# A change to a kernel

A Trainium2 kernel in Tile. Each change is traced through the code before it is run; then its result is given, and at the end why.

## The inputs

From the reference program:

~~~python
D_MODEL = 1024
BATCH = 1
SEQ = 128
DEPTH = 2
DEC_BATCH = 1
DEC_SEQ = 512
PAST_LEN = 256
GRID_W = 64
HEAD_DIM = 64
MIX_WIDTH = D_MODEL
DIFF_WIDTH = MIX_WIDTH // 2
GQA_WIDTH = MIX_WIDTH - DIFF_WIDTH
DIFF_HEADS = DIFF_WIDTH // (2 * HEAD_DIM)
GQA_Q_HEADS = GQA_WIDTH // HEAD_DIM
GQA_KV_HEADS = 2
GQA_REP = GQA_Q_HEADS // GQA_KV_HEADS
DIFF_QK_COLS = 2 * DIFF_HEADS * HEAD_DIM
DIFF_V_COLS = DIFF_HEADS * 2 * HEAD_DIM
GQA_Q_COLS = GQA_Q_HEADS * HEAD_DIM
GQA_KV_COLS = GQA_KV_HEADS * HEAD_DIM
IN_COLS = 2 * DIFF_QK_COLS + DIFF_V_COLS + GQA_Q_COLS + 2 * GQA_KV_COLS
IN_SPLITS = (DIFF_QK_COLS,
             2 * DIFF_QK_COLS,
             2 * DIFF_QK_COLS + DIFF_V_COLS,
             2 * DIFF_QK_COLS + DIFF_V_COLS + GQA_Q_COLS,
             2 * DIFF_QK_COLS + DIFF_V_COLS + GQA_Q_COLS + GQA_KV_COLS)
FFN_HIDDEN = ((8 * D_MODEL + 3 * 256 - 1) // (3 * 256)) * 256
Q_BLOCK = 128
ROPE_THETA = 10000.0
EPS = 1e-6
~~~

The reference program's inputs, by name, type and shape:

~~~text
x_prompt: float32 [1, 128, 1024]
x_sample: float32 [1, 512, 1024]
cache_diff_k: float32 [1, 2, 256, 4, 2, 64]
cache_diff_v: float32 [1, 2, 256, 4, 128]
cache_gqa_k: float32 [1, 2, 256, 2, 64]
cache_gqa_v: float32 [1, 2, 256, 2, 64]
c: float32 [1, 1024]
c_ctx: float32 [1024]
w_mod: float32 [2, 1024, 6144]
b_mod: float32 [2, 6144]
norm_attn: float32 [2, 1024]
w_in: float32 [2, 1024, 2304]
q_norm_a: float32 [2, 64]
k_norm_a: float32 [2, 64]
lambda_q1: float32 [2, 64]
lambda_k1: float32 [2, 64]
lambda_q2: float32 [2, 64]
lambda_k2: float32 [2, 64]
subln: float32 [2, 128]
q_norm_b: float32 [2, 64]
k_norm_b: float32 [2, 64]
w_out: float32 [2, 1024, 1024]
norm_ffn: float32 [2, 1024]
w_gate_up: float32 [2, 1024, 5632]
w_down: float32 [2, 2816, 1024]
~~~

## The kernel

This version passes the check below. Lines that stand in the diff are not repeated here, as marked.

~~~python
import math
import numpy as np
import concourse.bacc as bacc
import concourse.bass as bass
import concourse.tile as tile
from concourse import mybir
from concourse.bass_utils import run_bass_kernel_spmd
from concourse.masks import make_identity
F32 = mybir.dt.float32
F32R = mybir.dt.float32r
I32 = mybir.dt.int32
AF = mybir.ActivationFunctionType
ALU = mybir.AluOpType
AX = mybir.AxisListType
PSUM = bass.MemoryType.PSUM
P = 128
D = 1024
KC = D // P
DEPTH = 2
SEQ = 128
DEC = 512
NT = SEQ + DEC
NTILE = NT // P
PAST = 256
HID = 2816
GRID_W = 64
HD = 64
EPS = 1e-6
HALF = NT // 2
NKEY = DEC + SEQ + PAST
CTX0 = DEC
OLD0 = DEC + SEQ
PARTS = (8, 8, 6)
class Net:
    def __init__(self, nc, tc, ins, outs, pools):
        self.nc, self.tc, self.ins, self.outs = nc, tc, ins, outs
        self.sb, self.ps = pools
        self.flip = 0
# ... lines 39 to 49 stand in the diff
        if bias is None:
            nc.scalar.activation(hi, src, AF.Copy)
            nc.vector.tensor_tensor(lo, src, hi.bitcast(F32), ALU.subtract)
        else:
            nc.scalar.activation(hi, src, AF.Identity, bias=bias)
            nc.vector.scalar_tensor_tensor(lo, src, bias, hi.bitcast(F32), ALU.add, ALU.subtract)
    def rsqrt(self, out, src, scale, n):
        v = self.nc.vector
        a = self.t([P, 32], "rs_a", bufs=2)[:, :n]
        b = self.t([P, 32], "rs_b", bufs=2)[:, :n]
        c = self.t([P, 32], "rs_c", bufs=2)[:, :n]
        v.tensor_scalar(a, src, scale, EPS, ALU.mult, ALU.add)
        v.tensor_scalar(b.bitcast(I32), a.bitcast(I32), 1, None, ALU.logical_shift_right)
        v.tensor_scalar(c.bitcast(I32), b.bitcast(I32), -1, 0x5F3759DF, ALU.mult, ALU.add)
        for i in range(3):
            v.scalar_tensor_tensor(b, c, -0.5, a, ALU.mult, ALU.mult)
            v.tensor_tensor(b, b, c, ALU.mult)
            v.scalar_tensor_tensor(out if i == 2 else c, b, 1.5, c, ALU.add, ALU.mult)
    def setup(self):
        nc, ins = self.nc, self.ins
        self.ident = self.t([P, P], "ident")
        make_identity(nc, self.ident)
        self.ones = self.t([P, 1], "ones")
        nc.vector.memset(self.ones, 1.0)
        self.rope = self.t([P, 4, 2 * HD], "rope")
        self.rows = []
        for l in range(DEPTH):
            r = self.t([P, P], "rows", bufs=2)
            nc.vector.memset(r, 0.0)
            nc.sync.dma_start(r[0:48], ins["b_mod"][l].rearrange("(r c) -> r c", c=P))
            nc.sync.dma_start(r[48:56], ins["norm_attn"][l].rearrange("(r c) -> r c", c=P))
            nc.sync.dma_start(r[56:64], ins["norm_ffn"][l].rearrange("(r c) -> r c", c=P))
            nc.sync.dma_start(r[64:65], ins["subln"][l:l + 1])
            if l == 0:
                nc.sync.dma_start(r[72:80], ins["c"].rearrange("o (r c) -> (o r) c", c=P))
                nc.sync.dma_start(r[80:88], ins["c_ctx"].rearrange("(r c) -> r c", c=P))
            self.rows.append(r)
        self.vec, self.modT = [], []
        for l in range(DEPTH):
            pt = self.mm()
            nc.tensor.transpose(pt[:, 0:P], self.rows[l], self.ident)
            v = self.t([P, 96], "vec", bufs=2)
            nc.vector.tensor_copy(v, pt[:, 0:96])
            self.vec.append(v)
            self.modT.append(self.t([P, 48, 2], "modT", bufs=2))
        self.cT = self.t([P, KC, 32], "cT")
        nc.vector.memset(self.cT, 0.0)
        nc.scalar.activation(self.cT[:, :, 0], self.vec[0][:, 72:80], AF.Silu)
        nc.scalar.activation(self.cT[:, :, 1], self.vec[0][:, 80:88], AF.Silu)
    def setup_layers(self):
        nc, ins = self.nc, self.ins
        nc.sync.dma_start(self.rope, ins["rope"].rearrange("(t p) d -> p t d", p=P))
        self.gain, self.nlam = [], []
        for l in range(DEPTH):
            g = self.t([P, 4, HD], "gain", bufs=2)
            for i, n in enumerate(("q_norm_a", "k_norm_a", "q_norm_b", "k_norm_b")):
                nc.sync.dma_start(g[:, i], ins[n][l].partition_broadcast(P))
            lv = self.t([P, 4, HD], "P", bufs=3)
            for i, n in enumerate(("lambda_q1", "lambda_q2", "lambda_k1", "lambda_k2")):
                nc.sync.dma_start(lv[:, i], ins[n][l].partition_broadcast(P))
            for i in (0, 2):
                nc.vector.tensor_scalar(g[:, i], g[:, i], HD ** -0.5, None, ALU.mult)
            self.gain.append(g)
            s = self.t([P, 2], "lams", bufs=1)
            nc.vector.tensor_tensor(lv[:, 0:2], lv[:, 0:2], lv[:, 2:4], ALU.mult)
            nc.vector.tensor_reduce(s, lv[:, 0:2], AX.X, ALU.add)
            nc.scalar.activation(s, s, AF.Exp)
            lam = self.t([P, 1], "lam", bufs=2)
            init = 0.8 - 0.6 * math.exp(-0.3 * l)
            nc.vector.scalar_tensor_tensor(lam, s[:, 0:1], init, s[:, 1:2], ALU.add, ALU.subtract)
            self.nlam.append(lam)
            nc.vector.tensor_scalar(self.vec[l][:, 64:65], self.vec[l][:, 64:65], 1.0 - init, None, ALU.mult)
    def load_x(self):
        nc, ins = self.nc, self.ins
        self.xT = [self.t([P, NT], f"x{k}") for k in range(KC)]
        halves = {}
        for h in range(2):
            for t in range(NTILE):
                xt = self.t([P, 512], f"k{h * NTILE + t}")
                src = ins["x_prompt"][0] if t == 0 else ins["x_sample"][0, (t - 1) * P:t * P]
                nc.sync.dma_start(xt, src[:, h * 512:(h + 1) * 512])
# ... lines 131 to 152 stand in the diff
        for i in range(4):
            nc.tensor.transpose(pt[:, i * P:(i + 1) * P], m[:, i * P:(i + 1) * P], self.ident)
        for c in range(2):
            src = pt.rearrange("p (i j c) -> p j i c", i=4, j=4)[:, :, :, c]
# ... lines 157 to 162 stand in the diff
        self.ssq = self.t([P, NT], "PT", bufs=2)
    def stat_add(self, k):
        nc = self.nc
        if k == 0:
            nc.scalar.activation(self.ssq, self.xT[0], AF.Square)
        else:
            sq = self.t([P, NT], "P", bufs=3)
            nc.scalar.activation(sq, self.xT[k], AF.Square)
            nc.vector.tensor_tensor(self.ssq, self.ssq, sq, ALU.add)
    def scale_vec(self, l, which):
        nc = self.nc
        a = self.t([P, KC, 2], "A", bufs=2)
        off = 48 if which == 0 else 56
        mo = 8 if which == 0 else 32
        for c in range(2):
            nc.vector.scalar_tensor_tensor(a[:, :, c], self.modT[l][:, mo:mo + KC, c], 1.0,
                                           self.vec[l][:, off:off + KC], ALU.add, ALU.mult)
        return a
    def norm(self, l, which):
        nc = self.nc
        a = self.scale_vec(l, which)
        sh = 0 if which == 0 else 3
        st = self.mm()
        for t in range(NTILE):
# ... lines 187 to 193 stand in the diff
        hi = [self.t([P, NT], f"hi{k}", F32R) for k in range(KC)]
        lo = [self.t([P, NT], f"lo{k}", F32R) for k in range(KC)]
        segs = ((0, P, 1), (P, HALF, 0), (HALF, NT, 0))
        for s, e, c in segs:
            for k in range(KC):
                tmp = self.t([P, NT], "Q", bufs=6)[:, 0:e - s]
                nc.vector.scalar_tensor_tensor(tmp, self.xT[k][:, s:e], a[:, k, c:c + 1], rb[:, s:e],
                                               ALU.mult, ALU.mult)
                self.split(hi[k][:, s:e], lo[k][:, s:e], tmp, bias=self.m(l, sh, k, c))
        return hi, lo
    def wstream(self):
        ins = self.ins
        specs = []
        def rows(w):
            return lambda c0, n: lambda raw: [(raw[:, :, 0:n], w[:, c0:c0 + n].rearrange("(k p) c -> p k c", p=P))]
        for l in range(DEPTH):
            w = ins["w_in"][l]
            for b in self.blocks:
                c0 = b[1]
                key = ("in", l, c0)
                if b[0] == "qb":
                    r0 = b[2]
                    def load(raw, w=w, r0=r0):
                        out = []
                        for r in range(2):
                            for g in range(2):
                                c = 1536 + g * 256 + (r0 + r) * HD
                                out.append((raw[:, :, (2 * r + g) * HD:(2 * r + g + 1) * HD],
                                            w[:, c:c + HD].rearrange("(k p) c -> p k c", p=P)))
                        return out
                else:
                    load = rows(w)(c0, 256)
                for i in range(2):
                    specs.append((key, KC, load, (slice(4 * i, 4 * i + 4), slice(0, 256)), [4, 256]))
            w = ins["w_out"][l]
            for c0 in range(0, D, 256):
                def load(raw, w=w, c0=c0):
                    out = [(raw[:, 0:4, :], w[0:512, c0:c0 + 256].rearrange("(k p) c -> p k c", p=P))]
                    for g in range(2):
                        out.append((raw[g * 64:(g + 1) * 64, 4:8, :],
                                    w[512 + g * 256:512 + (g + 1) * 256, c0:c0 + 256].rearrange("(r p) c -> p r c", p=HD)))
                    return out
                for i in range(2):
                    specs.append((("out", l, c0), KC, load, (slice(0, KC), slice(i * P, (i + 1) * P)), [KC, P]))
            j0 = 0
            for n in PARTS:
                w = ins["w_gate_up"][l]
                for j in range(j0, j0 + n, 2):
                    for i in range(2):
                        for u in range(2):
                            c0 = u * HID + j * P
                            specs.append((("gu", l, c0), KC, rows(w)(c0, 256),
                                          (slice(0, KC), slice(i * P, (i + 1) * P)), [KC, P]))
                w = ins["w_down"][l][j0 * P:(j0 + n) * P]
                for c0 in range(0, D, 256):
                    for i in range(2):
                        specs.append((("dn", l, j0, c0), n, rows(w)(c0, 256),
                                      (slice(0, n), slice(i * P, (i + 1) * P)), [n, P]))
                j0 += n
        self.specs = specs
        self.raws, self.wt, self.pos, self.prepped, self.loaded = {}, {}, 0, 0, 0
    def w_load(self, upto):
        while self.loaded < min(upto, len(self.specs)):
            key, n, load, sl, shape = self.specs[self.loaded]
            if key not in self.raws:
                raw = self.t([P, 2048], "raw", bufs=2)
                v = raw.rearrange("p (k c) -> p k c", c=256)[:, 0:n]
                for dst, src in load(v):
                    self.nc.sync.dma_start(dst, src)
                self.raws[key] = v
            self.loaded += 1
    def w_prep(self, upto):
        upto = min(upto, len(self.specs))
        while self.prepped < upto:
            i = self.prepped
            self.w_load(i + 1)
            key, n, load, sl, shape = self.specs[i]
            src = self.raws[key][:, sl[0], sl[1]]
            hi = self.t([P, 1024], "whi", F32R, bufs=4).rearrange("p (k c) -> p k c", c=shape[1])[:, 0:shape[0]]
            lo = self.t([P, 1024], "wlo", F32R, bufs=4).rearrange("p (k c) -> p k c", c=shape[1])[:, 0:shape[0]]
            self.split(hi, lo, src)
            self.wt[i] = (hi, lo)
            self.prepped += 1
    def w_next(self, ahead=2):
        i = self.pos
        self.w_prep(i + 1 + ahead)
        self.pos += 1
        return self.wt.pop(i)
    def prod(self, out, pairs):
        n = len(pairs)
        for i, ((lh, ll), (rh, rl)) in enumerate(pairs):
            self.nc.tensor.matmul(out, lhsT=lh, rhs=rh, start=(i == 0), stop=False)
            self.nc.tensor.matmul(out, lhsT=lh, rhs=rl, start=False, stop=False)
            self.nc.tensor.matmul(out, lhsT=ll, rhs=rh, start=False, stop=(i == n - 1))
# ... lines 288 to 347 stand in the diff
        nc.vector.tensor_tensor(v, v, r.unsqueeze(3).broadcast_to([P, NTILE, 2, HD]), ALU.mult)
        f = d.rearrange("p t (h e) -> p (t h) e", e=HD)
        nc.gpsimd.tensor_tensor(f, f, self.gain[l][:, gi:gi + 1].broadcast_to([P, 2 * NTILE, HD]), ALU.mult)
        lat = v[:, 1:NTILE]
        tmp = self.t([P, 4, 2, HD], "PT", bufs=2)
        hh = HD // 2
        cos, sin = self.rope[:, :, 0:HD], self.rope[:, :, HD:2 * HD]
        for a in range(2):
            s = sin[:, :, a * hh:(a + 1) * hh].unsqueeze(2).broadcast_to([P, 4, 2, hh])
            nc.gpsimd.tensor_tensor(tmp[:, :, :, a * hh:(a + 1) * hh], lat[:, :, :, (1 - a) * hh:(2 - a) * hh], s,
                                    ALU.mult)
        nc.vector.tensor_tensor(lat, lat, cos.unsqueeze(2).broadcast_to([P, 4, 2, HD]), ALU.mult)
        nc.vector.tensor_tensor(lat, lat, tmp, ALU.add)
    def load_cache(self, l):
# ... lines 362 to 368 stand in the diff
        nc = self.nc
# ... lines 370 to 379 stand in the diff
        src = ps[:, 0:NKEY]
        nc.scalar.activation(ka[0:64], src[0:64], AF.Copy)
        nc.scalar.activation(kb[64:128], src[64:128], AF.Copy)
        nc.vector.tensor_tensor(ka[64:128], src[0:64], ka[0:64].bitcast(F32), ALU.subtract)
        nc.vector.tensor_tensor(kb[0:64], src[64:128], kb[64:128].bitcast(F32), ALU.subtract)
    def scores(self, Q, j, ks, t):
        nc = self.nc
        Qd, Ql = Q[j], Q[2]
        s = self.S()
# ... lines 389 to 418 stand in the diff
        src = ps[:, 0:NT]
        for j in range(2):
            half = src[64 * j:64 * j + 64]
            nc.scalar.activation(Q[j][64 * j:64 * j + 64], half, AF.Copy)
# ... lines 423 to 470 stand in the diff
            nc.scalar.activation(sq, o, AF.Square)
            for t in range(NTILE):
                c = h * NTILE + t
                nc.tensor.matmul(st[:, c:c + 1], lhsT=sq[:, t * P:(t + 1) * P], rhs=self.ones, start=True, stop=True)
# ... lines 475 to 482 stand in the diff
                                 start=True, stop=True)
            nc.vector.scalar_tensor_tensor(o, o, self.vec[l][:, 64:65], rb[:, 0:NT], ALU.mult, ALU.mult)
            self.split(hi[h], lo[h], o)
    def residual(self, l, act, which, n, last):
        nc = self.nc
        hi, lo = act
        if last:
            self.stat_begin()
        for mb in range(KC):
            w = self.w_next()
            s, a0, a1 = self.acc2()
            for out, c in ((a0, 0), (a1, HALF)):
                self.prod(out, [((w[0][:, k], w[1][:, k]), (hi[k][:, c:c + HALF], lo[k][:, c:c + HALF]))
                                for k in range(n)])
            x = self.xT[mb]
            for b, e, c, src in ((0, P, 1, a0[:, 0:P]), (P, HALF, 0, a0[:, P:HALF]), (HALF, NT, 0, a1)):
                nc.vector.scalar_tensor_tensor(x[:, b:e], src, self.m(l, which, mb, c), x[:, b:e], ALU.mult, ALU.add)
            if last:
                self.stat_add(mb)
    def ffn(self, l, h):
        nc = self.nc
        hi, lo = h
        for pi, n in enumerate(PARTS):
            ahi = [None] * n
            alo = [None] * n
            for j in range(n):
                wg = self.w_next()
                g, g0, g1 = self.acc2()
                for out, c in ((g0, 0), (g1, HALF)):
                    self.prod(out, [((wg[0][:, k], wg[1][:, k]), (hi[k][:, c:c + HALF], lo[k][:, c:c + HALF]))
                                    for k in range(KC)])
                sg = self.t([P, 2, HALF], "P", bufs=3)
                nc.scalar.activation(sg, g.rearrange("p (t c) -> p t c", c=512)[:, :, 0:HALF], AF.Silu)
                wu = self.w_next()
                u, u0, u1 = self.acc2()
                for out, c in ((u0, 0), (u1, HALF)):
                    self.prod(out, [((wu[0][:, k], wu[1][:, k]), (hi[k][:, c:c + HALF], lo[k][:, c:c + HALF]))
                                    for k in range(KC)])
                nc.vector.tensor_tensor(sg, u.rearrange("p (t c) -> p t c", c=512)[:, :, 0:HALF], sg, ALU.mult)
                ahi[j] = self.t([P, NT], f"k{j}", F32R)
                alo[j] = self.t([P, NT], f"q{j}", F32R)
                self.split(ahi[j], alo[j], sg.rearrange("p t c -> p (t c)"))
            self.residual(l, (ahi, alo), 5, n, pi == len(PARTS) - 1 and l < DEPTH - 1)
# ... lines 526 to 532 stand in the diff
            src = ps[:, 0:NT].rearrange("p (t c) -> p t c", c=P)
            if k % 2:
                nc.vector.tensor_copy(o, src)
            else:
                nc.scalar.copy(o, src)
            nc.sync.dma_start(self.outs["yp"][0][:, k * P:(k + 1) * P], o[:, 0])
            nc.sync.dma_start(self.outs["ys"][0][:, k * P:(k + 1) * P].rearrange("(t p) c -> p t c", p=P), o[:, 1:])
    def run(self):
# ... lines 541 to 567 stand in the diff
        "subln", "q_norm_b", "k_norm_b", "w_out", "norm_ffn", "w_gate_up", "w_down")
_OUTS = (("yp", (1, SEQ, D)), ("ys", (1, DEC, D)), ("dk", (1, DEPTH, SEQ, 4, 2, HD)), ("dv", (1, DEPTH, SEQ, 4, 2 * HD)),
         ("gk", (1, DEPTH, SEQ, 2, HD)), ("gv", (1, DEPTH, SEQ, 2, HD)))
def rope_table():
    t = np.arange(DEC)
    freqs = np.float32(10000.0) ** (-np.arange(0, HD // 2, 2, dtype=np.float32) / np.float32(HD // 2))
    row = (t // GRID_W).astype(np.float32)[:, None] * freqs
    col = (t % GRID_W).astype(np.float32)[:, None] * freqs
    ang = np.concatenate([row, col], axis=-1).astype(np.float32)
    c, s = np.cos(ang), np.sin(ang)
    return np.ascontiguousarray(np.concatenate([c, c, -s, s], axis=-1).astype(np.float32))
def kernel(**inputs):
    nc = bacc.Bacc("TRN2", target_bir_lowering=False, num_devices=1, dynamic_dma_scratch_size=1024)
    arrays, ins, outs = {}, {}, {}
    for name in _INS + ("rope",):
        a = rope_table() if name == "rope" else np.ascontiguousarray(inputs[name])
        arrays["in_" + name] = a
# ... lines 585 to 591 stand in the diff
    got = r.results[0]
    return tuple(got["out_" + name] for name, _ in _OUTS)
~~~

## The check

Each version is built for the chip and then run in the instruction-level simulator with its race detector on. The run must end, and the outputs must be finite and agree with the reference within bounds. A version can fail by a data race, a semaphore race, a deadlock, NaN or inf, wrong values, a read of memory that it has not written, or a refusal by the build. The simulator fills memory that was never written with NaN and refuses most reads of bytes that still belong to an earlier tile. Tile gives a tile its slot at its first write; tiles of one tag take their slots in the order in which the code first writes them, while other ready work may be reordered; a deadlock over slots is found when the kernel is built.

## Change 1, to the kernel above

~~~diff
--- before.py
+++ after.py
@@ -39,11 +39,16 @@
     def t(self, shape, tag, dt=F32, bufs=1):
         return self.sb.tile(shape, dt, tag=tag, name=tag, bufs=bufs)
     def S(self):
-        return self.ps.tile([P, 1024], F32, tag="S", name="S", bufs=3)
+        return self.ps.tile([P, 1024], F32, tag="S", name="S", bufs=2)
+    def T(self):
+        return self.ps.tile([P, 1024], F32, tag="T", name="T", bufs=1)
+    def ST(self):
+        self.flip = (self.flip + 1) % 3
+        return self.S() if self.flip else self.T()
     def mm(self):
         return self.ps.tile([P, 512], F32, tag="mm", name="mm", bufs=2)
     def acc2(self):
-        s = self.S()
+        s = self.ST()
         return s, s[:, 0:HALF], s[:, 512:512 + HALF]
     def split(self, hi, lo, src, bias=None):
         nc = self.nc
@@ -131,22 +136,34 @@
                 halves[h, t] = xt
         self.stat_begin()
         for k in range(KC):
-            ps = self.S()
+            ps = self.ST()
             for t in range(NTILE):
                 nc.tensor.transpose(ps[:, t * P:(t + 1) * P], halves[k // 4, t][:, (k % 4) * P:(k % 4 + 1) * P],
                                     self.ident)
             nc.vector.tensor_copy(self.xT[k], ps[:, 0:NT])
             self.stat_add(k)
-    def mod(self, l, g):
+    def mod(self, l, g, wide):
         nc = self.nc
         w = self.ins["w_mod"]
         acc = self.mm()
         for k in range(KC):
-            raw = self.t([P, 2048], "raw", bufs=2)
-            nc.sync.dma_start(raw, w[l, k * P:(k + 1) * P, g * 2048:(g + 1) * 2048])
+            src = w[l, k * P:(k + 1) * P, g * 2048:(g + 1) * 2048]
+            if wide and k % 2:
+                parts = [self.t([P, 1024], tag, bufs=4) for tag in ("whi", "wlo")]
+            else:
+                raw = self.t([P, 2048], "raw", bufs=2)
+                parts = [raw[:, 0:1024], raw[:, 1024:2048]]
+            if wide and k % 2:
+                for i in range(2):
+                    nc.sync.dma_start(parts[i], src[:, i * 1024:(i + 1) * 1024])
+            else:
+                nc.sync.dma_start(raw, src)
             for j in range(4):
-                nc.tensor.matmul(acc[32 * j:32 * j + 32, :], lhsT=self.cT[:, k, :], rhs=raw[:, j * 512:(j + 1) * 512],
+                nc.tensor.matmul(acc[32 * j:32 * j + 32, :], lhsT=self.cT[:, k, :],
+                                 rhs=parts[j // 2][:, (j % 2) * 512:(j % 2 + 1) * 512],
                                  start=(k == 0), stop=(k == KC - 1), tile_position=(0, 32 * j))
+            if k < KC - 1:
+                yield
         m = self.t([P, 512], "P", bufs=3)
         nc.vector.tensor_copy(m, acc)
         pt = self.mm()
@@ -157,6 +174,7 @@
             dst = self.modT[l][:, 16 * g:16 * g + 16, c].rearrange("p (j i) -> p j i", i=4)
             bias = self.vec[l][:, 16 * g:16 * g + 16].rearrange("p (j i) -> p j i", i=4)
             nc.vector.tensor_tensor(dst, src, bias, ALU.add)
+        yield
     def m(self, l, which, k, c):
         return self.modT[l][:, which * KC + k, c:c + 1]
     def stat_begin(self):
@@ -187,7 +205,7 @@
             nc.tensor.matmul(st[:, t:t + 1], lhsT=self.ssq[:, t * P:(t + 1) * P], rhs=self.ones, start=True, stop=True)
         r = self.t([P, NTILE], "rstd", bufs=2)
         self.rsqrt(r, st[:, 0:NTILE], 1.0 / D, NTILE)
-        rb = self.S()
+        rb = self.T()
         for t in range(NTILE):
             nc.tensor.matmul(rb[:, t * P:(t + 1) * P], lhsT=r[:, t:t + 1].broadcast_to([P, P]), rhs=self.ident,
                              start=True, stop=True)
@@ -288,60 +306,79 @@
     blocks = (("ka", 512, 0), ("ka", 768, 2), ("kv", 2048, 4), ("va", 1024, 0), ("va", 1280, 256),
               ("qa", 0, 0), ("qa", 256, 2), ("qb", 1536, 0), ("qb", 1792, 2))
     def project(self, l, h):
+        self.load_cache(l)
+        post, late = None, []
+        for i, block in enumerate(self.blocks):
+            done = self.project_block(l, h, block, i == len(self.blocks) - 1)
+            if post:
+                self.project_post(l, late, *post)
+            post = done
+        self.project_post(l, late, *post)
+        for f in late:
+            f()
+    def project_block(self, l, h, block, final):
+        nc = self.nc
+        hi, lo = h
+        kind, c0, arg = block
+        w = [self.w_next(0 if final else 2), self.w_next(0 if final else 2)]
+        dst = []
+        if kind in ("qa", "qb"):
+            pr0 = arg if kind == "qa" else arg + 4
+            dst = [self.t([P, NTILE, P], f"q{pr0 + i}") for i in range(2)]
+            self.q.update({pr0 + i: dst[i] for i in range(2)})
+        elif kind == "ka":
+            dst = [self.t([P, NTILE, P], "Q", bufs=6) for i in range(2)]
+        elif kind == "kv":
+            dst = [self.t([P, NTILE, P], "Q", bufs=6)]
+        nh = 2 * len(dst)
+        ss = self.t([P, NTILE * 4], "ss", bufs=2)[:, 0:NTILE * nh] if nh else None
+        for t0, nt in ((0, 2), (2, 2), (4, 1)):
+            ps = self.S() if nt == 2 else self.mm()
+            for i in range(nt):
+                tt = (t0 + i) * P
+                self.prod(ps[:, i * 512:i * 512 + 256],
+                          [((hi[k][:, tt:tt + P], lo[k][:, tt:tt + P]),
+                            (w[k // 4][0][:, k % 4], w[k // 4][1][:, k % 4])) for k in range(KC)])
+            pv = ps.rearrange("p (t c) -> p t c", c=512)[:, 0:nt]
+            if kind == "va":
+                nc.scalar.activation(self.V[:, t0:t0 + nt, arg:arg + 256], pv[:, :, 0:256], AF.Copy)
+                continue
+            for i, d in enumerate(dst):
+                nc.scalar.activation(d[:, t0:t0 + nt, :], pv[:, :, i * P:(i + 1) * P], AF.Copy)
+            if kind == "kv":
+                nc.scalar.activation(self.V[:, t0:t0 + nt, 512:640], pv[:, :, P:2 * P], AF.Copy)
+            sq = self.t([P, 2, 256], "P", bufs=3)[:, 0:nt, 0:nh * HD]
+            nc.scalar.activation(sq, pv[:, :, 0:nh * HD], AF.Square)
+            nc.vector.tensor_reduce(ss.rearrange("p (t h) -> p t h", t=NTILE)[:, t0:t0 + nt],
+                                    sq.rearrange("p t (h d) -> p t h d", d=HD), AX.X, ALU.add)
+        return kind, arg, dst, ss
+    def project_post(self, l, late, kind, arg, dst, ss):
         nc, outs = self.nc, self.outs
-        hi, lo = h
-        self.load_cache(l)
-        for kind, c0, arg in self.blocks:
-            w = [self.w_next(), self.w_next()]
-            if kind in ("qa", "qb"):
-                pr0 = arg if kind == "qa" else arg + 4
-                dst = [self.t([P, NTILE, P], f"q{pr0 + i}") for i in range(2)]
-                self.q.update({pr0 + i: dst[i] for i in range(2)})
-            elif kind == "ka":
-                dst = [self.t([P, NTILE, P], "Q", bufs=6) for i in range(2)]
+        for f in late:
+            f()
+        late.clear()
+        if kind == "va":
+            if arg:
+                late.append(lambda: nc.sync.dma_start(outs["dv"][0, l].rearrange("s h d -> s (h d)"),
+                                                      self.V[:, 0, 0:512]))
+            return
+        nh = 2 * len(dst)
+        r = self.t([P, NTILE * 4], "rq", bufs=2)[:, 0:NTILE * nh]
+        self.rsqrt(r, ss, 1.0 / HD, NTILE * nh)
+        r = r.rearrange("p (t h) -> p t h", t=NTILE)
+        gi = {"qa": 0, "ka": 1, "qb": 2, "kv": 3}[kind]
+        for i, d in enumerate(dst):
+            self.finish_heads(l, d, r[:, :, 2 * i:2 * i + 2], gi)
+            pr = arg + i
+            if kind == "ka":
+                late.append(lambda d=d, pr=pr: nc.sync.dma_start(
+                    outs["dk"][0, l, :, pr].rearrange("s c d -> s (c d)"), d[:, 0]))
             elif kind == "kv":
-                dst = [self.t([P, NTILE, P], "Q", bufs=6)]
-            nh = 0 if kind == "va" else 2 * len(dst)
-            ns = NTILE * max(nh, 1)
-            ss = self.t([P, NTILE * 4], "ss", bufs=2)[:, 0:ns]
-            ssv = ss.rearrange("p (t h) -> p t h", t=NTILE)
-            for t0, nt in ((0, 2), (2, 2), (4, 1)):
-                ps = self.S()
-                for i in range(nt):
-                    tt = (t0 + i) * P
-                    self.prod(ps[:, i * 512:i * 512 + 256],
-                              [((hi[k][:, tt:tt + P], lo[k][:, tt:tt + P]),
-                                (w[k // 4][0][:, k % 4], w[k // 4][1][:, k % 4])) for k in range(KC)])
-                pv = ps.rearrange("p (t c) -> p t c", c=512)[:, 0:nt]
-                if kind == "va":
-                    nc.scalar.activation(self.V[:, t0:t0 + nt, arg:arg + 256], pv[:, :, 0:256], AF.Copy)
-                    continue
-                for i, d in enumerate(dst):
-                    nc.scalar.activation(d[:, t0:t0 + nt, :], pv[:, :, i * P:(i + 1) * P], AF.Copy)
-                if kind == "kv":
-                    nc.scalar.activation(self.V[:, t0:t0 + nt, 512:640], pv[:, :, P:2 * P], AF.Copy)
-                sq = self.t([P, 2, 256], "P", bufs=3)[:, 0:nt, 0:nh * HD]
-                nc.scalar.activation(sq, pv[:, :, 0:nh * HD], AF.Square)
-                nc.vector.tensor_reduce(ssv[:, t0:t0 + nt], sq.rearrange("p t (h d) -> p t h d", d=HD),
-                                        AX.X, ALU.add)
-            if kind == "va":
-                if arg:
-                    nc.sync.dma_start(outs["dv"][0, l].rearrange("s h d -> s (h d)"), self.V[:, 0, 0:512])
-                continue
-            r = self.t([P, NTILE * 4], "rq", bufs=2)[:, 0:ns]
-            self.rsqrt(r, ss, 1.0 / HD, ns)
-            r = r.rearrange("p (t h) -> p t h", t=NTILE)
-            gi = {"qa": 0, "ka": 1, "qb": 2, "kv": 3}[kind]
-            for i, d in enumerate(dst):
-                self.finish_heads(l, d, r[:, :, 2 * i:2 * i + 2], gi)
-                if kind in ("ka", "kv"):
-                    pr = arg + i
-                    if kind == "ka":
-                        nc.sync.dma_start(outs["dk"][0, l, :, pr].rearrange("s c d -> s (c d)"), d[:, 0])
-                    else:
-                        nc.sync.dma_start(outs["gk"][0, l].rearrange("s h d -> s (h d)"), d[:, 0])
-                        nc.sync.dma_start(outs["gv"][0, l].rearrange("s h d -> s (h d)"), self.V[:, 0, 512:640])
-                    self.stack_keys(l, pr, d)
+                late.append(lambda d=d: nc.sync.dma_start(outs["gk"][0, l].rearrange("s h d -> s (h d)"), d[:, 0]))
+                late.append(lambda: nc.sync.dma_start(outs["gv"][0, l].rearrange("s h d -> s (h d)"),
+                                                      self.V[:, 0, 512:640]))
+            if kind in ("ka", "kv"):
+                self.stack_keys(l, pr, d)
     def finish_heads(self, l, d, r, gi):
         nc = self.nc
         v = d.rearrange("p t (h e) -> p t h e", e=HD)
@@ -362,7 +399,12 @@
         nc, ins = self.nc, self.ins
         self.q = {}
         self.V = self.t([P, NTILE + 2, 640], "V")
-        self.ks = {}
+        self.ks, self.ck = {}, {}
+        for pr in range(5):
+            ck = self.t([P, 2, P], f"q{pr + 3}")
+            old = ins["cache_diff_k"][0, l, :, pr] if pr < 4 else ins["cache_gqa_k"][0, l]
+            nc.sync.dma_start(ck, old.rearrange("(t p) a d -> p t (a d)", p=P))
+            self.ck[pr] = ck
         nc.sync.dma_start(self.V[:, NTILE:, 0:512], ins["cache_diff_v"][0, l].rearrange("(t p) h d -> p t (h d)", p=P))
         nc.sync.dma_start(self.V[:, NTILE:, 512:640], ins["cache_gqa_v"][0, l].rearrange("(t p) h d -> p t (h d)", p=P))
     def stack_keys(self, l, pr, d):
@@ -370,10 +412,8 @@
         ka = self.t([P, NKEY], f"k{2 * pr}", F32R)
         kb = self.t([P, NKEY], f"k{2 * pr + 1}", F32R)
         self.ks[pr] = (ka, kb)
-        ck = self.t([P, 2, P], "ck", bufs=2)
-        old = self.ins["cache_diff_k"][0, l, :, pr] if pr < 4 else self.ins["cache_gqa_k"][0, l]
-        nc.sync.dma_start(ck, old.rearrange("(t p) a d -> p t (a d)", p=P))
-        ps = self.S()
+        ck = self.ck[pr]
+        ps = self.T()
         tiles = [d[:, t] for t in range(1, NTILE)] + [d[:, 0]] + [ck[:, t] for t in range(2)]
         for i, src in enumerate(tiles):
             nc.tensor.transpose(ps[:, i * P:(i + 1) * P], src, self.ident)
@@ -389,30 +429,22 @@
         n = P if t == 0 else DEC + PAST
         cols = slice(t * P, (t + 1) * P)
         regs = ((0, P, CTX0),) if t == 0 else ((0, DEC, 0), (DEC, DEC + PAST, OLD0))
+        kk = ks[j]
         for a, b, k0 in regs:
-            kk = ks[j]
             nc.tensor.matmul(s[:, a:b], lhsT=Qd[:, cols], rhs=kk[:, k0:k0 + b - a], start=True, stop=False)
             nc.tensor.matmul(s[:, a:b], lhsT=Ql[64 * j:64 * j + 64, cols], rhs=kk[64 * j:64 * j + 64, k0:k0 + b - a],
                              start=False, stop=True)
         mx = self.t([P, 1], "mx", bufs=4)
         nc.vector.tensor_reduce(mx, s[:, 0:n], AX.X, ALU.max, negate=True)
-        p = self.t([P, DEC + PAST], "P", bufs=3)[:, 0:n]
+        p = self.t([P, 1024], "whi", bufs=4)[:, 0:n]
         den = self.t([P, 1], "den", bufs=4)
         nc.scalar.activation(p, s[:, 0:n], AF.Exp, bias=mx, accum_out=den)
         r = self.t([P, 1], "rden", bufs=4)
         nc.vector.reciprocal(r, den)
-        return p, r, n
-    def flip_weights(self, p, n):
-        nc = self.nc
-        ps = self.S()
-        for i in range(n // P):
-            nc.tensor.transpose(ps[:, i * P:(i + 1) * P], p[:, i * P:(i + 1) * P], self.ident)
-        pt = self.t([P, DEC + PAST], "PT", bufs=2)[:, 0:n]
-        nc.scalar.activation(pt, ps[:, 0:n], AF.Copy)
-        return pt
+        return p, r
     def stack_queries(self, pr):
         nc = self.nc
-        ps = self.S()
+        ps = self.T()
         for t in range(NTILE):
             nc.tensor.transpose(ps[:, t * P:(t + 1) * P], self.q[pr][:, t], self.ident)
         Q = [self.t([P, NT], "Q", F32R, bufs=6) for _ in range(3)]
@@ -423,48 +455,84 @@
             nc.scalar.activation(Q[j][64 - 64 * j:128 - 64 * j], half, AF.Copy)
             nc.vector.tensor_tensor(Q[2][64 * j:64 * j + 64], half, Q[j][64 * j:64 * j + 64].bitcast(F32), ALU.subtract)
         return Q
-    def attend(self, l, pr, mix):
+    def weights(self, l, isA, num):
+        nc = self.nc
+        (p0, r0), (p1, r1) = num
+        if isA:
+            nc.gpsimd.tensor_scalar(p1, p1, r1, self.nlam[l], ALU.mult, ALU.mult)
+            nc.vector.scalar_tensor_tensor(p0, p0, r0, p1, ALU.mult, ALU.subtract)
+            return [p0]
+        nc.gpsimd.tensor_scalar(p0, p0, r0, 1.0, ALU.mult, ALU.mult)
+        nc.gpsimd.tensor_scalar(p1, p1, r1, 1.0, ALU.mult, ALU.mult)
+        return [p0, p1]
+    def mix_values(self, l, pr, t, num, mix):
         nc = self.nc
         isA = pr < 4
-        Q = self.stack_queries(pr)
-        ks = self.ks[pr if isA else 4]
-        o = None
-        for t in (1, 2, 3, 4, 0):
-            vi = [0] if t == 0 else list(range(1, NTILE + 2))
-            p0, r0, n = self.scores(Q, 0, ks, t)
-            p1, r1, n = self.scores(Q, 1, ks, t)
-            if t in (0, 1):
-                o = self.mm()
-            oc = slice(0, P) if t == 0 else slice((t - 1) * P, t * P)
+        vi = [0] if t == 0 else list(range(1, NTILE + 2))
+        n = len(vi) * P
+        pts = []
+        for j, p in enumerate(self.weights(l, isA, num)):
+            if t or not j:
+                ps = self.T()
+            c0 = 0 if t else j * P
+            for i in range(len(vi)):
+                nc.tensor.transpose(ps[:, c0 + i * P:c0 + (i + 1) * P], p[:, i * P:(i + 1) * P], self.ident)
+            pt = self.t([P, 1024], "wlo", bufs=4)[:, 0:n]
+            nc.scalar.activation(pt, ps[:, c0:c0 + n], AF.Copy)
+            pts.append(pt)
+        if t == 1:
+            self.o = self.mm()
+        o = self.o[:, (t - 1) * P:t * P] if t else ps[:, 512:512 + P]
+        for i, v in enumerate(vi):
+            first, last = i == 0, i == len(vi) - 1
             if isA:
-                nc.gpsimd.tensor_scalar(p1, p1, r1, self.nlam[l], ALU.mult, ALU.mult)
-                nc.vector.scalar_tensor_tensor(p0, p0, r0, p1, ALU.mult, ALU.subtract)
-                pt = self.flip_weights(p0, n)
-                for i, v in enumerate(vi):
-                    nc.tensor.matmul(o[:, oc], lhsT=self.V[:, v, pr * P:(pr + 1) * P], rhs=pt[:, i * P:(i + 1) * P],
-                                     start=(i == 0), stop=(i == len(vi) - 1))
+                nc.tensor.matmul(o, lhsT=self.V[:, v, pr * P:(pr + 1) * P], rhs=pts[0][:, i * P:(i + 1) * P],
+                                 start=first, stop=last)
             else:
-                nc.gpsimd.tensor_scalar(p0, p0, r0, 1.0, ALU.mult, ALU.mult)
-                nc.gpsimd.tensor_scalar(p1, p1, r1, 1.0, ALU.mult, ALU.mult)
-                pts = [self.flip_weights(p0, n), self.flip_weights(p1, n)]
-                for i, v in enumerate(vi):
-                    for j in range(2):
-                        nc.tensor.matmul(o[64 * j:64 * j + 64, oc], lhsT=self.V[:, v, 512 + 64 * j:576 + 64 * j],
-                                         rhs=pts[j][:, i * P:(i + 1) * P],
-                                         start=(i == 0), stop=(i == len(vi) - 1), tile_position=(0, 64 * j))
-            if t in (0, 4):
-                cols = slice(0, P) if t == 0 else slice(P, NT)
-                src = o[:, 0:P] if t == 0 else o
-                if isA:
-                    od = self.q[pr].rearrange("p t c -> p (t c)")
-                    nc.vector.tensor_copy(od[:, cols], src)
-                else:
-                    hi, lo = mix
-                    self.split(hi[pr][:, cols], lo[pr][:, cols], src)
+                for j in range(2):
+                    nc.tensor.matmul(o[64 * j:64 * j + 64], lhsT=self.V[:, v, 512 + 64 * j:576 + 64 * j],
+                                     rhs=pts[j][:, i * P:(i + 1) * P], start=first, stop=last,
+                                     tile_position=(0, 64 * j))
+        if t in (0, 4):
+            cols = slice(P, NT) if t else slice(0, P)
+            src = self.o if t else o
+            if isA:
+                nc.vector.tensor_copy(self.q[pr].rearrange("p t c -> p (t c)")[:, cols], src)
+            else:
+                self.split(mix[0][pr][:, cols], mix[1][pr][:, cols], src)
+    def attention(self, l):
+        mix = ([self.t([P, NT], f"hi{k}", F32R) for k in range(KC)],
+               [self.t([P, NT], f"lo{k}", F32R) for k in range(KC)])
+        units = [(pr, t) for pr in range(8) for t in (1, 2, 3, 4, 0)]
+        side = [self.mod(l, 1, False), self.mod(l, 2, False)]
+        if l + 1 < DEPTH:
+            side.append(self.mod(l + 1, 0, False))
+        norm = self.subln(l, mix)
+        Q = {0: self.stack_queries(0)}
+        queue = []
+        for u, (pr, t) in enumerate(units):
+            ks = self.ks[pr if pr < 4 else 4]
+            queue.append((pr, t, [self.scores(Q[pr], j, ks, t) for j in range(2)]))
+            if t == 3 and pr < 7:
+                Q[pr + 1] = self.stack_queries(pr + 1)
+            if len(queue) > 1:
+                a, b, num = queue.pop(0)
+                self.mix_values(l, a, b, num, mix)
+            if u >= 21:
+                next(norm, None)
+            while side:
+                if next(side[0], self) is not self:
+                    break
+                side.pop(0)
+            if not side and u > 32:
+                self.w_load(self.pos + 4)
+        a, b, num = queue.pop(0)
+        self.mix_values(l, a, b, num, mix)
+        return mix
     def subln(self, l, mix):
         nc = self.nc
         hi, lo = mix
-        st = self.mm()
+        st = self.T()
         for h in range(4):
             o = self.q[h].rearrange("p t c -> p (t c)")
             sq = self.t([P, NT], "P", bufs=3)
@@ -475,8 +543,9 @@
         r = self.t([P, 4 * NTILE], "rsub", bufs=1)
         self.rsqrt(r, st[:, 0:4 * NTILE], 1.0 / P, 4 * NTILE)
         for h in range(4):
+            yield
             o = self.q[h].rearrange("p t c -> p (t c)")
-            rb = self.S()
+            rb = self.T()
             for t in range(NTILE):
                 c = h * NTILE + t
                 nc.tensor.matmul(rb[:, t * P:(t + 1) * P], lhsT=r[:, c:c + 1].broadcast_to([P, P]), rhs=self.ident,
@@ -526,7 +595,7 @@
     def store(self):
         nc = self.nc
         for k in range(KC):
-            ps = self.S()
+            ps = self.ST()
             for t in range(NTILE):
                 nc.tensor.transpose(ps[:, t * P:(t + 1) * P], self.xT[k][:, t * P:(t + 1) * P], self.ident)
             o = self.t([P, NTILE, P], "Q", bufs=6)
@@ -541,27 +610,15 @@
         self.wstream()
         self.setup()
         self.load_x()
-        self.mod(0, 0)
+        for _ in self.mod(0, 0, True):
+            pass
         self.setup_layers()
         for l in range(DEPTH):
             self.w_prep(self.pos + 2)
-            h = self.norm(l, 0)
-            self.project(l, h)
-            mix = ([self.t([P, NT], f"hi{k}", F32R) for k in range(KC)],
-                   [self.t([P, NT], f"lo{k}", F32R) for k in range(KC)])
-            for pr in range(8):
-                self.attend(l, pr, mix)
-                if pr == 0:
-                    self.mod(l, 1)
-                elif pr == 2:
-                    self.mod(l, 2)
-                elif pr == 4:
-                    self.subln(l, mix)
-                    if l + 1 < DEPTH:
-                        self.mod(l + 1, 0)
+            self.project(l, self.norm(l, 0))
+            mix = self.attention(l)
             self.residual(l, mix, 2, KC, True)
-            h = self.norm(l, 1)
-            self.ffn(l, h)
+            self.ffn(l, self.norm(l, 1))
         self.store()
 _INS = ("x_prompt", "x_sample", "cache_diff_k", "cache_diff_v", "cache_gqa_k", "cache_gqa_v", "c", "c_ctx", "w_mod",
         "b_mod", "norm_attn", "w_in", "q_norm_a", "k_norm_a", "lambda_q1", "lambda_k1", "lambda_q2", "lambda_k2",
@@ -585,7 +642,7 @@
         ins[name] = nc.dram_tensor("in_" + name, a.shape, mybir.dt.from_np(a.dtype), kind="ExternalInput").ap()
     for name, shape in _OUTS:
         outs[name] = nc.dram_tensor("out_" + name, shape, F32, kind="ExternalOutput").ap()
-    with tile.TileContext(nc) as tc:
+    with tile.TileContext(nc, schedule_with_timeline_sim=True) as tc:
         with tc.tile_pool(name="sb", bufs=1) as sb, tc.tile_pool(name="ps", bufs=1, space=PSUM) as ps:
             Net(nc, tc, ins, outs, (sb, ps)).run()
     r = run_bass_kernel_spmd(nc, [arrays], core_ids=[0])
~~~

### Trace

1. The diff, hunk by hunk.
 - Pool helpers: PSUM tag "S" goes from 3 to 2 slots and a tag "T" of 1 slot is added. `ST()` rotates S, S, T, and `acc2` uses it.
 - `load_x` and `store` take `ST()`. `mod` becomes a generator; when `wide`, odd k loads into "whi"/"wlo".
 - `norm`: `rb` moves to T.
 - `project` is split into `project_block`/`project_post`, with post one block late and output DMAs later still. The one-tile group uses `mm()`.
 - `load_cache` loads all five old-key tiles early under tags q3..q7; tag "ck" goes.
 - `scores` puts p in "whi". `mix_values` puts pt in "wlo", and the t=0 output in T's columns 512:640.
 - `attention` pipelines scores one unit ahead and interleaves `mod`, `subln` and `w_load`.
 - `run` is adapted, and `TileContext` gets `schedule_with_timeline_sim=True`.

2. PSUM space. S is 2 × 4 KiB, T is 4 KiB, mm is 2 × 2 KiB: 16 KiB, which is the 16 KiB per partition that the Trainium skill's PSUM page gives. The total equals the old 3 × 4 + 4, so it fits exactly.

3. Slot rule used below: if, at each first write of a tag in program order, fewer than `bufs` earlier tiles still have later accessors, then every slot wait points backward and no cycle forms.

4. Tag T, one slot. `norm` reads `rb` in the segment loop, where only "Q" tiles are made. `stack_keys` and `stack_queries` fill and drain T inside one call. In `mix_values` with pr ≥ 4 and t ≠ 0, j=0 transposes, copies to pt, and only then does j=1 take a new T. With t=0, `if t or not j` keeps one tile for both j, and the last read is the copy or split at the end of the same call.
 Does `subln` hold T over a yield? `st` is last read by `self.rsqrt(r, st...)` before the first yield; each `rb` is last read by the `scalar_tensor_tensor` before the next yield. In `ffn`, g is read by Silu before u is allocated. T is always free when asked for.

5. Tag mm, two slots, with `mod` holding `acc` over seven yields. u=0: acc is tile 1. u=1: `mix_values(0,1)` makes `self.o`, tile 2. u=4 handles (0,4) and copies `self.o` out. u=6 makes o for pr 1, tile 3, in the freed slot. u=7 is the eighth trip of `mod`: `tensor_copy(m, acc)` ends acc before `pt = self.mm()`, tile 4. u=8: the first `mod` is exhausted, returns the sentinel and is popped; the second starts acc as tile 5 after pt was read. Middle trip u=15: o for pr 2 was copied out at u=14, so only acc is live before pt. At most two are live. In `project_block` the mm tile is drained within its group.

6. Tags whi, wlo and rden, four slots each. Are prepared weights still live when attention begins? Layer 0 has 9 × 2 = 18 input specs. Block 7's second call has i=15 and runs `w_prep(18)`; block 8 calls `w_next(0)`, so prepped stays 18 and pos reaches 18. Nothing is outstanding. In the loop, unit u writes two p while unit u−1 holds two: four, then `mix_values` ends two. rden follows the same count: four. wlo holds at most two pts. `residual` starts after the last `mix_values`. The wide `mod` uses four whi and four wlo tiles (k = 1, 3, 5, 7), all before `self.w_prep(self.pos + 2)`.

7. Tag raw, two slots. Attention's `mod` tiles are each consumed by the matmuls of their own trip. `w_load(self.pos + 4)` runs only with `not side and u > 32`: upto is 22, specs 18..21, keys ("out", l, 0) and ("out", l, 256), exactly two tiles. `residual` first needs a third at spec 22, after specs 18 and 19 have been split. No wait points forward. For l=1 `side` has two entries and ends at u=16.

8. Tag Q, six slots. The two ka blocks and kv hold 2 + 2 + 1 = 5 tiles before the earliest is released. Their late DMAs are flushed at the start of the following posts: kv's at va's post. `stack_queries(0)` comes after all of these. At t == 3, Q[pr] and Q[pr+1] make 3 + 3 = 6, and Q[pr−1] has no further reader.

9. Tag ss, two slots: block i+1 writes its ss before block i's post, and block i+2 comes after that post. For va, ss is None and post returns before using it.

10. Do the early key tiles collide with q? ck[0] sits in q3 up to ck[4] in q7. Readers are `stack_keys` in the posts of blocks 0, 1 and 2, which run after blocks 1, 2 and 3. q3 is rewritten at block 6 and q4..q7 at blocks 7 and 8. Layer 1's loads come after the last `ffn` reader of the q tags. `self.ck[pr]` is filled for pr 0..4, the very indices `arg + i` gives.

11. Late DMAs: the lambdas bind d and pr by default arguments. Each is issued after `finish_heads` wrote d[:, 0], and `stack_keys` only reads d. dv is queued by the second va post, when both V halves are written. dk, gk, gv and dv are all flushed by the qa post.

12. Does `subln` start with q[0..3] finished? Unit 19 is (3, 0), handled at u=20; `next(norm, None)` starts at u=21. It needs five calls, u=21..25, and 19 are available. It writes hi/lo[0..3], while `split(mix[0][pr]...)` writes 4..7. q[pr] is overwritten only after `stack_queries(pr)` has read it.

13. `mod` coverage: groups 1 and 2 of layer l finish by u=15 and group 0 of l+1 by u=23, all before `residual` and the next `norm`. The wide halves, `parts[j // 2]` columns `(j % 2) * 512`, give the same columns as j*512.

14. Bank and written bits. At t=0 the transposes fill columns 0:256, bank 0 of T; o at 512 is in bank 1, so its start flag does not touch what ACT copies. The four 128-column groups in `self.o` run one after another; the Trainium skill's PSUM page says a first matmul clears bits, not data, so finished groups survive. `acc`, kept open across units, has its bank to itself and one 32-partition quadrant per j, so each start clears only its own quadrant. Same-bank accesses by two engines within a tile are ordered by the dependency tracking.

15. Operands. The GpSimd instructions in `weights` act on p, r and nlam, all SBUF. Shapes: n = 768 for six value tiles matches p[:, 0:768]; n = 128 for t=0. `pv` from a 512-column mm tile with c=512 gives t=1, matching nt=1. All 20 or 10 ss columns are written by the three groups before rsqrt. SBUF shrinks: "ck" goes and "P" falls from 768 to 640 columns.

16. `schedule_with_timeline_sim=True` is an option whose effect is not printed; it can change order among ready work, and steps 4 to 9 hold for any such order.

17. Weighing: no fault was found. The riskiest new access is p sharing "whi" with the weight stream at four live tiles; it is closed by `self.w_next(0 if final else 2)`. Next comes `acc` held in mm, closed by the copy before `pt`. The forecast is a pass, with the remaining doubt on the scheduler option.

Verdict before the run: it passes the check (chance of passing: 86 in 100).

### Result

The version passed the check.

## Why change 1 passed

A near version deadlocked:

~~~text
DeadlockException: Deadlock detected!
Tile V_8894 (needed by I-8905, InstDMACopy from kernel.py::408) is waiting for a slot of tag 'V' (without tag= or offset=, a tile's tag is its name) of pool 'sb' (bufs=1); all of that tag's slots are held by V_462.
Tile P_3196 (needed by I-3197, InstActivation from kernel.py::539) is waiting for a slot of tag 'P' (without tag= or offset=, a tile's tag is its name) of pool 'sb' (bufs=3); all of that tag's slots are held by P_3175, P_3182, P_3189.
[cut]
~~~

From that version to this one:

~~~diff
--- before.py
+++ after.py
@@ -533,5 +533,5 @@
         nc = self.nc
         hi, lo = mix
-        st = self.mm()
+        st = self.T()
         for h in range(4):
             o = self.q[h].rearrange("p t c -> p (t c)")
@@ -643,5 +643,5 @@
     for name, shape in _OUTS:
         outs[name] = nc.dram_tensor("out_" + name, shape, F32, kind="ExternalOutput").ap()
-    with tile.TileContext(nc) as tc:
+    with tile.TileContext(nc, schedule_with_timeline_sim=True) as tc:
         with tc.tile_pool(name="sb", bufs=1) as sb, tc.tile_pool(name="ps", bufs=1, space=PSUM) as ps:
             Net(nc, tc, ins, outs, (sb, ps)).run()
~~~

The place most easily broken is the single line `st = self.T()` in `subln`. In layer 0 `subln` starts at u=21. There the third `mod` holds `acc` in one of the two "mm" slots (u=16 to 23), and `mix_values(4,1)` has just put `self.o` in the other until u=24. T is free, because `mix_values` has copied its transposes out.

The near version's `st = self.mm()` asks for a third mm tile. `acc` frees its slot only after `tensor_copy(m, acc)`, whose `m` has tag "P" and is first written after the four `sq` tiles. Three `sq` tiles fill "P" and wait for their matmuls into `st`. `self.o` is no way out: its later units need T after `rb`, which needs `st`. That closes the cycle.

The message fits: P_3196, an InstActivation, waits while P_3175, P_3182 and P_3189 hold "P". Counted from the hunk header, line 539 is `nc.scalar.activation(sq, o, AF.Square)` in `subln`, so these are the four `sq`. The V line is likely layer 1's cache load behind it. The message is cut, so no mm line is seen.

The deciding rule is from the code and Tile's slot order: a first write may not wait for the slot of a tile whose last reader in turn waits on that write. The near version also lacked `schedule_with_timeline_sim=True`; no run with either edit alone is shown.

On a chip. No chip run of this version is shown, and a pass in the simulator leaves that open.

The trace in hindsight. The forecast was right. Step 4 decided it: `st` in T is last read by `self.rsqrt(r, st...)` before the first yield, so T is free again. Step 5's "At most two are live" is true, but it stopped at u=15 and never counted u=21 to 23, where `acc` and `self.o` fill mm and only `st` being in T keeps the count at two. Step 17 ranked "whi" as riskiest, not `st`. Step 16 rested on an option whose effect is not printed. The pass settles, for the build and simulator, the slot counts in steps 4 to 9.

To carry over. When a generator keeps a PSUM tile open across interleaved work, count that tag's live tiles at every unit where another generator starts, and check whether the holder's release needs a tag the newcomer fills.
